# A change to a kernel

A Trainium2 kernel in Tile. Each change is traced through the code before it is run; then its result is given, and at the end why.

## The inputs

From the reference program:

~~~python
D_MODEL = 1024
BATCH = 1
SEQ = 512
DEPTH = 2
HEAD_DIM = 64
A_HEADS = 4
B_HEADS = 6
C_Q_HEADS = 6
C_KV_HEADS = 2
C_GROUP = C_Q_HEADS // C_KV_HEADS
A_W = A_HEADS * HEAD_DIM
B_W = B_HEADS * HEAD_DIM
C_W = C_Q_HEADS * HEAD_DIM
C_KV_W = C_KV_HEADS * HEAD_DIM
Q_BLOCK = 128
BAND_BLOCK = 128
SWA_WINDOW = 128
DILATED_PATTERNS = ((128, 1), (512, 4), (2048, 16))
ROPE_THETA = 10000.0
RMS_EPS = 1e-6
SPLIT_SIZES = (A_W, A_W, A_W, A_HEADS, A_W,
               B_W, B_W, B_W, B_W,
               C_W, C_KV_W, C_KV_W, C_W,
               D_MODEL, D_MODEL, D_MODEL)
IN_COLS = sum(SPLIT_SIZES)
N_MEM = 256
A_QK_DIM = 64
A_V_DIM = 2 * A_QK_DIM
A_QK_COLS = A_HEADS * 2 * A_QK_DIM
A_WIDTH = A_HEADS * A_V_DIM
POOL_WINDOWS = (2, 4, 8, 16)
POOL_GROUPS = len(POOL_WINDOWS)
POOL_GROUP_DIM = (D_MODEL // 2) // POOL_GROUPS
POOL_WIDTH = POOL_GROUPS * POOL_GROUP_DIM
EVEN_IN = 2 * A_QK_COLS + A_WIDTH + POOL_WIDTH
EVEN_MIX = A_WIDTH + POOL_WIDTH
X_HEADS = 4
def setup_inputs(seed=0):
    out = dict(first_inputs(seed))
    for name, value in second_inputs(seed + 1).items():
        if name != "x":
            out[name + "_2"] = value
    return out
def setup_inputs(seed=0):
    import zlib
    import numpy as np
    out = dict(_drawn_inputs(seed))
    spreads = {}
    factors = {'sinks': 8.0,
     'mem_norm_g_2': 8.0,
     'norm_xattn_g_2': 8.0,
     'final_norm_g_2': 7.882,
     'lambda_q1_2': 3.095,
     'lambda_k1_2': 8.0,
     'subln_g_2': 4.844,
     'norm_mlp_g_2': 2.921}
    for name, (base, spread) in spreads.items():
        noise = np.random.default_rng([zlib.crc32(name.encode()), seed]).standard_normal(out[name].shape)
        drawn = base * np.exp(spread * noise) if base else spread * noise
        out[name] = __import__('jax').numpy.asarray(drawn.astype(out[name].dtype))
    for name, factor in factors.items():
        out[name] = (out[name] * factor).astype(out[name].dtype)
    return out
~~~

## The kernel

This version passes the check below. Parts that the changes do not touch are left out, as marked.

~~~python
import math
from contextlib import ExitStack
import numpy as np
import concourse.bass as bass
import concourse.tile as tile
from concourse import mybir
from concourse._compat import with_exitstack
# ... lines 8 to 13 stand in the diff
PSUM = bass.MemoryType.PSUM
DRAM = bass.MemoryType.DRAM
P = 128
S = 512
D = 1024
# ... lines 19 to 27 stand in the diff
        self.acc = None
        self.hi, self.lo = [None] * KC, [None] * KC
    def chunk(self, k):
        kr, nc, n = self.kr, self.kr.nc, self.n
        xk = self.x[k]
        if self.g is not None:
            gk = self.g[:, k:k + 1]
            hi = kr.tl("xhi", F32R)
            lo = kr.tl("xlo", F32R)
            nc.scalar.activation(hi[:, :n], xk, AF.Identity, scale=gk)
# ... lines 38 to 47 stand in the diff
        self.steps = [self.per_token] + [self.per_row] * (row or square)
        self.keep_row, self.square = row, square
        self.kr.hooks = list(self.steps)
        return self
    def per_token(self):
        self._rs = self.kr.rstd_tm(self.acc, self.n, 1.0 / D)
    def per_row(self):
        kr, n = self.kr, self.n
        ps = kr.row_form(self._rs, n)
        self._RB = kr.tl("RB")
        kr.nc.scalar.copy(self._RB[:, :n], ps[:, :n])
        if self.square:
            self._RB2 = kr.tl("RB")
            kr.nc.vector.tensor_tensor(self._RB2[:, :n], self._RB[:, :n], self._RB[:, :n], op=ALU.mult)
    @property
    def rs(self):
# ... lines 64 to 67 left out
    def RB(self):
# ... lines 69 to 76 left out
class JointNorm(Norm):
    def __init__(self, kr, x, gf, g):
        both = kr.cpool.tile([P, KC], F32, name="g_joint")
        kr.nc.vector.tensor_tensor(both, gf, g, op=ALU.mult)
        super().__init__(kr, x, both)
        self.gf, self.acc2 = gf, None
    def chunk(self, k):
        kr, nc = self.kr, self.kr.nc
# ... lines 85 to 94 stand in the diff
        kr, nc = self.kr, self.kr.nc
        self.rs1 = kr.rstd_tm(self.acc, S, 1.0 / D)
        r2, rs = kr.sm(NT), kr.sm(NT)
        nc.vector.tensor_tensor(r2, self.rs1, self.rs1, op=ALU.mult)
        nc.vector.tensor_tensor(rs, self.rs1, kr.rstd_tm(self.acc2, S, 1.0 / D, r2), op=ALU.mult)
        self._rs = rs
    def per_row(self):
        kr, nc = self.kr, self.kr.nc
        super().per_row()
        ps = kr.row_form(self.rs1, S)
        RB = kr.tl("RB")
        nc.scalar.copy(RB, ps)
        for k in range(KC):
            nc.vector.scalar_tensor_tensor(self.x[k], self.x[k], self.gf[:, k:k + 1], RB, op0=ALU.mult, op1=ALU.mult)
class Kernel:
    def __init__(self, ctx, tc, t, out):
        self.ctx, self.tc, self.nc, self.t, self.out = ctx, tc, tc.nc, t, out
        self.pool = ctx.enter_context(tc.tile_pool(name="work", bufs=1))
        self.cpool = ctx.enter_context(tc.tile_pool(name="const", bufs=1))
        self.ps = ctx.enter_context(tc.tile_pool(name="ps", bufs=1, space=PSUM))
        self.dram = ctx.enter_context(tc.tile_pool(name="dram", bufs=1, space=DRAM))
        self.n = 0
        self.hooks = []
        self.ahead = []
    def tick(self):
        if self.hooks:
            self.hooks.pop(0)()
    def tl(self, tag, dt=F32, shape=(P, S)):
        self.n += 1
# ... lines 124 to 130 stand in the diff
    def const(self, name, dt=F32, pool=None):
        ap = self.t[name]
        c = (pool or self.cpool).tile(list(ap.shape), F32, name=f"c_{name}")
        self.nc.sync.dma_start(c, ap)
        if dt == F32:
            return c
        return self.recast(name, c, dt, pool)
    def recast(self, name, src, dt, pool=None):
        c = (pool or self.cpool).tile([src.shape[0], src.shape[1]], dt, name=f"cc_{name}")
        self.nc.vector.tensor_copy(c, src)
        return c
# ... lines 142 to 148 stand in the diff
        nc = self.nc
# ... lines 150 to 156 stand in the diff
        self.mhalf = self.cpool.tile([P, 4], F32, name="mhalf")
        nc.gpsimd.memset(self.mhalf, -0.5)
    def g(self, name):
        o, w = VEC[name]
        return self.vec[:, o:o + w]
    def load(self, ap):
        raw = self.tl("raw", F32, (P, D))
        self.nc.sync.dma_start(raw[:, :ap.shape[-1]], ap)
        return raw
    def unit(self, ap):
        nc, f = self.nc, ap.shape[-1]
        raw = self.ahead.pop(0) if self.ahead else self.load(ap)
        hi = self.tl("whi", F32R, (P, D))
        lo = self.tl("wlo", F32R, (P, D))
        nc.scalar.copy(hi[:, :f], raw[:, :f])
        nc.vector.tensor_tensor(lo[:, :f], raw[:, :f], hi[:, :f].bitcast(F32), op=ALU.subtract)
# ... lines 173 to 175 left out
        mm(ps, lh, rh, start=start, stop=False)
        mm(ps, lh, rl, start=False, stop=False)
        mm(ps, ll, rh, start=False, stop=stop)
    def fm_into(self, ps, hi, lo, xh, xl, ks, n=S, start=True, stop=True, w0=0):
        for i, k in enumerate(ks):
            c = slice((k - w0) * P, (k - w0 + 1) * P)
            self.mm3(ps[:, :n], hi[:, c], lo[:, c], xh[k][:, :n], xl[k][:, :n],
                     start and i == 0, stop and i == len(ks) - 1)
    def fm(self, ap, xh, xl, ks=tuple(range(KC)), n=S):
        hi, lo = self.unit(ap)
        ps = self.psum("acc")
        self.fm_into(ps, hi, lo, xh, xl, ks, n)
        self.tick()
        return ps
    def tm(self, aps, xh, xl, ncol, nt=NT, between=None):
        acc = [self.psum("acc") for _ in range(nt)]
        k = 0
        for u in range(aps.shape[0]):
            hi, lo = self.unit(aps[u])
            for j in range(2):
                c = slice(j * ncol, (j + 1) * ncol)
                for i in range(nt):
                    q = slice(i * P, (i + 1) * P)
                    self.mm3(acc[i][:, :ncol], xh[k][:, q], xl[k][:, q], hi[:, c], lo[:, c], k == 0, k == KC - 1)
# ... lines 200 to 204 left out
        return acc
    def split(self, src, tag_hi, tag_lo, scale=None, n=S):
# ... lines 207 to 211 left out
    def split_into(self, hi, lo, src, scale=None):
        nc = self.nc
        if scale is None:
            nc.scalar.copy(hi, src)
# ... lines 216 to 219 left out
    def rstd_tm(self, acc, n, scale, times=None):
        nc, nt = self.nc, n // P
        ps = self.psum("t")
        for i in range(nt):
            nc.tensor.matmul(ps[:, i:i + 1], acc[:, i * P:(i + 1) * P], self.ones[:, 0:1], start=i == 0, stop=i == nt - 1)
        v = self.sm(nt)
        if times is None:
            nc.vector.tensor_scalar(v, ps[:, :nt], scale, EPS, op0=ALU.mult, op1=ALU.add)
        else:
            nc.vector.scalar_tensor_tensor(v, ps[:, :nt], scale, times, op0=ALU.mult, op1=ALU.mult)
            nc.vector.tensor_scalar(v, v, EPS, None, op0=ALU.add)
        rs = self.sm(nt)
        nc.gpsimd.tensor_tensor(rs, v, self.mhalf[:, :nt], op=ALU.pow)
# ... lines 233 to 239 stand in the diff
        nc.tensor.matmul(ps[:, :n], self.ones, d[:, :n], start=True, stop=True)
        return ps
    def residual(self, k, ps, nm, scale=None):
        nc = self.nc
# ... lines 244 to 255 stand in the diff
        ps = self.psum("s")
        mm(ps[:, :n], qh[rows, q], kh[rows, :n], start=True, stop=False)
        mm(ps[:, :n], qh[rows, q], kl[rows, :n], start=False, stop=False)
        mm(ps[:, :n], ql[rows, q], kh[rows, :n], start=False, stop=False)
        ex = extra(i, n)
        for e, (lhsT, rhs, c) in enumerate(ex):
# ... lines 262 to 268 stand in the diff
    def causal_probs(self, *args):
        pr = []
        for i in range(NT):
            p, r = self.causal_tile(i, *args)
            self.normalise(p, P * (i + 1), r)
            pr.append(p)
# ... lines 275 to 277 left out
    def causal_pv(self, pr, vh, vl):
        nc = self.nc
        where = {}
        for grp in ((0,), (1, 3), (2,)):
            t = self.psum("t")
            o = 0
            for j in grp:
                where[j] = (len(where), o)
                for i in range(j, NT):
                    nc.tensor.transpose(t[:, o:o + P], pr[i][:, j * P:(j + 1) * P], self.ident)
                    o += P
            hi, lo = self.split(t[:, :o], "pth", "ptl", n=o)
            o = 0
            for j in grp:
                w = (NT - j) * P
                where[j] = (hi[:, o:o + w], lo[:, o:o + w])
                o += w
        ps = self.psum("o")
        for j in range(NT):
            hi, lo = where[j]
            self.mm3(ps[:, j * P:], vh(j), vl(j), hi, lo, j == 0, j == NT - 1)
        return ps
    def band_scores(self, rows, qh, ql, kh, kl, sink):
        nc, mm = self.nc, self.nc.tensor.matmul
        den, nm = self.sm(NT), self.sm(NT)
        pr, pss = [], []
        for i2 in range(2):
            ps = self.psum("s")
            pss.append(ps)
            for i in (2 * i2, 2 * i2 + 1):
                q = slice(i * P, (i + 1) * P)
# ... lines 309 to 311 left out
                mm(ps[:, o:e], qh[rows, q], kh[rows, k0:(i + 1) * P], start=True, stop=False)
                mm(ps[:, o:e], qh[rows, q], kl[rows, k0:(i + 1) * P], start=False, stop=False)
                mm(ps[:, o:e], ql[rows, q], kh[rows, k0:(i + 1) * P], start=False, stop=False)
                mm(ps[:, o:e], self.identB, self.bandB[:, (P if i == 0 else 0):], start=False, stop=True)
                nc.vector.tensor_reduce(nm[:, i:i + 1], ps[:, o:e], axis=AX.X, op=ALU.max, negate=True)
        nsk, sk = sink
        m = self.sm(NT)
        nc.vector.tensor_scalar(m, nm, nsk, None, op0=ALU.min)
        for i in range(NT):
# ... lines 321 to 327 stand in the diff
        nc.scalar.activation(es, m, AF.Exp, bias=sk)
        d2 = self.sm(NT)
        nc.vector.tensor_tensor(d2, den, es, op=ALU.add)
        r = self.sm(NT)
        nc.vector.reciprocal(r, d2)
        for i in range(NT):
# ... lines 334 to 338 left out
    def band_pv(self, pr, vh, vl):
# ... lines 340 to 343 left out
        got = {}
        for grp in ((0, 1), (2, 3)):
            t = self.psum("t")
            o = 0
            spans = []
            for j in grp:
                b = o
                for i in range(j, min(j + 2, NT)):
                    nc.tensor.transpose(t[:, o:o + P], blk(i, j), self.ident)
                    o += P
                spans.append((j, b, o))
            hi, lo = self.split(t[:, :o], "pth", "ptl", n=o)
            for j, b, e in spans:
                got[j] = (hi[:, b:e], lo[:, b:e])
        ps = self.psum("o")
        for c, j in enumerate((0, 2, 1, 3)):
            hi, lo = got[j]
            w = hi.shape[1]
            self.mm3(ps[:, j * P:j * P + w], vh(j), vl(j), hi, lo, c == 0, c == 3)
        return ps
# ... lines 364 to 372 stand in the diff
        return sz
# ... lines 374 to 388 stand in the diff
        nc.vector.scalar_tensor_tensor(raw, raw, scale, cc, op0=ALU.mult, op1=ALU.mult)
        nc.vector.scalar_tensor_tensor(sw, sw, scale, ss, op0=ALU.mult, op1=ALU.mult)
        nc.vector.tensor_tensor(raw, raw, sw, op=ALU.add)
        return self.split(raw, "qk", "qk")
    def gated(self, yt, ps, sz, r):
        rows = slice(64 * r, 64 * r + 64)
        self.nc.vector.tensor_tensor(yt[rows, :], ps[rows, :], sz[rows, :], op=ALU.mult)
    def first_layer(self, l, nm, nxt, cp):
        nc, t = self.nc, self.t
        wf, wa, wv = t["w_fm"][l], t["w_va"][l], t["w_vbc"][l]
        yh, yl = [None] * KC, [None] * KC
        def close(c, yt):
            yh[c], yl[c] = self.split(yt, "y", "y", scale=0.5)
        acc = self.tm(wa, nm.hi, nm.lo, 260)
        zf = self.sm(16)
        vah = [self.tl("mg", F32R) for _ in range(2)]
        val = [self.tl("mg", F32R) for _ in range(2)]
        for i in range(NT):
            rs = nm.rs[:, i:i + 1]
            nc.vector.scalar_tensor_tensor(zf[:, 4 * i:4 * i + 4], acc[i][:, 256:260], rs, self.bf[:, 4 * l:4 * l + 4],
                                           op0=ALU.mult, op1=ALU.add)
            c = slice(256 * (i % 2), 256 * (i % 2) + 256)
            self.split_into(vah[i // 2][:, c], val[i // 2][:, c], acc[i][:, :256], rs)
        def decay():
            az, e, lg, lf = self.sm(16), self.sm(16), self.sm(16), self.sm(16)
            nc.vector.scalar_tensor_tensor(az, zf, -1.0, zf, op0=ALU.mult, op1=ALU.min)
            nc.scalar.activation(e, az, AF.Exp)
# ... lines 416 to 422 stand in the diff
            crow = self.tl("RB", F32R)
            nc.vector.tensor_copy(crow, self.zero.to_broadcast([P, S]))
            for o in (0, 64):
                nc.scalar.copy(crow[o:o + 4, :], ps[0:4, :])
                nc.vector.tensor_tensor(crow[o + 32:o + 36, :], ps[0:4, :], crow[0:4, :].bitcast(F32), op=ALU.subtract)
            return crow
        for p in range(2):
            qh, ql = self.qk_plain(wf[p], nm, 0.125)
            kh, kl = self.qk_plain(wf[2 + p], nm, 1.0)
# ... lines 432 to 451 stand in the diff
        vbh, vbl = [], []
        for i in range(NT):
            hi, lo = self.split(acc[i], "mg", "mg", scale=nm.rs[:, i:i + 1])
            vbh.append(hi)
            vbl.append(lo)
        for p in range(3):
# ... lines 458 to 468 stand in the diff
        kh, kl = self.qk_rope(wf[18], nm, 1.0, cc, ss)
# ... lines 470 to 476 stand in the diff
                pr = self.band_scores(slice(64 * r, 64 * r + 64), qh, ql, kh, kl, sink)
# ... lines 478 to 494 stand in the diff
                if b == 0:
                    nc.vector.scalar_tensor_tensor(m, ths[b], 1.0, ps, op0=ALU.add, op1=ALU.mult)
                else:
                    nc.vector.scalar_tensor_tensor(ths[b], ths[b], 1.0, ps, op0=ALU.add, op1=ALU.mult)
                    nc.vector.tensor_tensor(m, m, ths[b], op=ALU.add)
# ... lines 500 to 513 stand in the diff
                nm.chunk(k)
            nm.finish()
            self.joint = JointNorm(self, self.x, self.g("final_norm_g"), self.g("norm_mix0"))
            self.zero = cp.tile([P, 1], F32, name="zero")
# ... lines 518 to 528 stand in the diff
            nc.sync.dma_start(self.sink, t["sinks"].to_broadcast([P, 12]))
            self.nsink = cp.tile([P, 12], F32, name="nsink")
            nc.vector.tensor_scalar(self.nsink, self.sink, -1.0, None, op0=ALU.mult)
            for l in range(2):
                nxt = Norm(self, self.x, self.g("norm_g1")) if l == 0 else self.joint
                self.first_layer(l, nm, nxt, cp)
                nm = nxt.finish()
        return nm
    def second_block(self, nm):
        nc, t = self.nc, self.t
        for l in range(2):
            nxt = Norm(self, self.x, self.g(f"norm_x{l}"))
            mem = (self.even if l == 0 else self.odd)(nm, nxt)
            nm = nxt.finish(row=False)
            nxt = Norm(self, self.x, self.g(f"norm_mlp{l}"))
            self.cross(l, nm, nxt, mem)
            nm = nxt.finish(square=True)
            nxt = Norm(self, self.x, self.g("norm_mix1") if l == 0 else None)
            self.mlp(l, nm, nxt)
# ... lines 548 to 578 stand in the diff
            c = slice(M * (k % 2), M * (k % 2) + M)
            self.split_into(hi[:, c], lo[:, c], m[:, :M])
            mh.append(hi[:, c])
            ml.append(lo[:, c])
        return mh, ml
    def mem_values(self, l, g, mem, between=None):
        acc = self.tm(self.t["xv"][l, g], *mem, 512, nt=2, between=between)
# ... lines 586 to 592 stand in the diff
            nc.vector.tensor_tensor(lv[:, 128 * i:128 * i + 64], lv[:, 128 * i:128 * i + 64],
                                    lv[:, 128 * i + 64:128 * i + 128], op=ALU.mult)
            nc.vector.tensor_reduce(sc[:, i:i + 1], lv[:, 128 * i:128 * i + 64], axis=AX.X, op=ALU.add)
        e = self.sm(2)
        nc.scalar.activation(e, sc, AF.Exp)
        nl = self.cpool.tile([P, 1], F32, name="nlam")
        nc.vector.tensor_tensor(nl, e[:, 1:2], e[:, 0:1], op=ALU.subtract)
        nc.vector.tensor_scalar(nl, nl, -init, None, op0=ALU.add)
        return nl
    def even_prep(self):
        nc, t = self.nc, self.t
        init = 0.8 - 0.6 * math.exp(-0.3 * 0)
# ... lines 605 to 622 stand in the diff
        nlam, sg, bd = self.nlam, self.sg, self.bd
        acc = self.tm(t["ab_v"], nm.hi, nm.lo, 512)
        vh, vl = [], []
        for i in range(NT):
            hi, lo = self.split(acc[i], "mg", "mg", scale=nm.rs[:, i:i + 1])
            vh.append(hi)
            vl.append(lo)
        yh, yl = [None] * KC, [None] * KC
# ... lines 631 to 637 stand in the diff
        def probs(h):
            qh, ql, kh, kl, th, tl = proj[h]
            ex = lambda i, n: [(self.flipR, th[:, S - n:], 0), (self.flipR, tl[:, S - n:], 0)]
# ... lines 641 to 647 stand in the diff
                pr.append(p1)
            return pr
# ... lines 650 to 656 stand in the diff
        def subln(h, o, rs):
            ps = self.row_form(rs, S)
            nc.vector.scalar_tensor_tensor(o, o, sg, ps, op0=ALU.mult, op1=ALU.mult)
            yh[h], yl[h] = self.split(o, "y", "y")
        def pool_in(g):
            w = 2 << g
            ps = self.fm(wf[8 + g], nm.hi, nm.lo)
            u = self.pad()
# ... lines 665 to 674 stand in the diff
            nc.vector.tensor_tensor(p[:, :w - 1], ed, u[:, 16:15 + w], op=ALU.subtract)
            return self.split(p, "y", "y")
        def pool_out(g, ph, pl):
            hi, lo = self.unit(t["pool_w"][g])
            ps = self.psum("acc")
            self.mm3(ps, hi[:, :P], lo[:, :P], ph, pl, True, True)
            yh[4 + g], yl[4 + g] = self.split(ps, "y", "y", scale=self.g("pool_scale")[:, g:g + 1])
        project(0)
        for h in range(4):
# ... lines 684 to 686 left out
            pooled = [pool_in(g) for g in ((), (0,), (1,), (2, 3))[h]]
            o, sq = values(h, pr)
            for g, pair in zip(((), (0,), (1,), (2, 3))[h], pooled):
                pool_out(g, *pair)
            subln(h, o, self.rstd_tm(sq, S, 1.0 / P))
        mem = self.mem_halves("mg")
# ... lines 693 to 701 stand in the diff
        nc, t = self.nc, self.t
        wf = t["conv_fm"]
        cw = self.g("conv_w")
# ... lines 705 to 717 stand in the diff
                                               op0=ALU.mult, op1=ALU.add)
            ps = self.fm(wf[n], nm.hi, nm.lo)
            nc.vector.tensor_tensor(y, y, nm.RB, op=ALU.mult)
            nc.vector.tensor_tensor(y, y, ps, op=ALU.mult)
            hi, lo = self.split(y, "y", "y")
            yh.append(hi)
            yl.append(lo)
        mem = self.mem_halves("mg")
        for n in range(KC):
            self.residual(n, self.fm(t["conv_out"][n], yh, yl), nxt)
        return mem
    def cross(self, l, nm, nxt, mem):
        nc, t, mm = self.nc, self.t, self.nc.tensor.matmul
        M = 256
        rs16 = None
        mh, ml = mem
        yh, yl = [None] * KC, [None] * KC
        for h in range(4):
            if h % 2 == 0:
                v = self.mem_values(l, h // 2, mem)
            q = []
            kh, kl = self.tl("qk", F32R), self.tl("qk", F32R)
            for d in range(2):
                n = 2 * h + d
                q.append(self.split(self.fm(t["xq"][l, n], nm.hi, nm.lo), "qk", "qk"))
                ps = self.fm(t["xk"][l, n], mh, ml, n=M)
                self.split_into(kh[:, M * d:M * d + M], kl[:, M * d:M * d + M], ps[:, :M])
            if rs16 is None:
                rs16 = self.sm(NT)
                nc.vector.tensor_scalar(rs16, nm.rs, 1.0 / 16.0, None, op0=ALU.mult)
            den, nx, b = self.sm(NT), self.sm(NT), self.sm(NT)
            pr = []
            for i2 in range(2):
                ps = self.psum("s")
                for i in (0, 1):
                    qs = slice((2 * i2 + i) * P, (2 * i2 + i + 1) * P)
                    for d in range(2):
                        ks = slice(M * d, M * d + M)
                        self.mm3(ps[:, M * i:M * i + M], q[d][0][:, qs], q[d][1][:, qs], kh[:, ks], kl[:, ks],
                                 d == 0, d == 1)
                c = slice(2 * i2, 2 * i2 + 2)
# ... lines 759 to 765 stand in the diff
                                         scale=rs16[:, a:a + 1], accum_out=den[:, a:a + 1])
                pr.append(p)
            r = self.sm(NT)
            nc.vector.reciprocal(r, den)
            for a in range(NT):
                ps_ = pr[a // 2][:, M * (a % 2):M * (a % 2) + M]
                nc.vector.tensor_scalar(ps_, ps_, r[:, a:a + 1], None, op0=ALU.mult)
            pt = []
            for j in range(2):
                tp = self.psum("t")
                for a in range(NT):
                    o = M * (a % 2) + P * j
                    nc.tensor.transpose(tp[:, a * P:(a + 1) * P], pr[a // 2][:, o:o + P], self.ident)
                pt.append(self.split(tp, "pth", "ptl"))
            for d in range(2):
                ps = self.psum("o")
                c = slice(M * (h % 2) + P * d, M * (h % 2) + P * d + P)
# ... lines 783 to 785 left out
        for n in range(KC):
            self.residual(n, self.fm(t["xo"][l, n], yh, yl), nxt)
    def mlp(self, l, nm, nxt):
        nc, t = self.nc, self.t
        for part in range(2):
# ... lines 791 to 797 stand in the diff
                ah.append(hi)
                al.append(lo)
            for n in range(KC):
                ps = self.psum("acc")
                for q in range(2):
# ... lines 803 to 807 left out
def body(ctx, tc, t, out):
    kr = Kernel(ctx, tc, t, out)
    nc = tc.nc
    BUFS["cs"] = 2
    kr.vec = kr.const("vec")
    kr.x = []
    for k in range(KC):
        xk = kr.cpool.tile([P, S], F32, name=f"x{k}")
# ... lines 816 to 821 left out
    if STOP == 1:
        for k in range(KC):
            nc.sync.dma_start(out[k], kr.x[k])
        return
    kr.p2 = ctx.enter_context(tc.tile_pool(name="second", bufs=1))
    kr.second_block(nm)
STOP = 0
def _fm(w):
    k, n = w.shape
    return np.ascontiguousarray(w.reshape(k // P, P, n // P, P).transpose(2, 1, 0, 3)).reshape(n // P, P, k)
def _tm(w):
    k, n = w.shape
    return np.ascontiguousarray(w.reshape(k // 256, 2, P, n).transpose(0, 2, 1, 3)).reshape(k // 256, P, 2 * n)
def _col(v):
    return np.ascontiguousarray(v.reshape(-1, P).T)
def _bucket(n):
    small = n < 16
    nf = np.maximum(n, 1).astype(np.float32)
    large = 16 + (np.log(nf / np.float32(16)) / np.float32(math.log(8.0)) * np.float32(16)).astype(np.int32)
    return np.where(small, n, np.minimum(large, 31))
def _shape_tables():
    r = np.arange(P)
    c = {}
# ... lines 845 to 862 stand in the diff
    co, si = np.cos(ang).T, np.sin(ang).T
    c["rope_c"] = np.concatenate([co, co, co, co], 0).astype(np.float32)
    c["rope_s"] = np.concatenate([-si, si, -si, si], 0).astype(np.float32)
    b = _bucket(511 - np.arange(S))
    oh = np.zeros((32, S), np.float32)
    oh[b, np.arange(S)] = 1.0
    c["onehot"] = oh
    return c
def _layout(i):
    a = {k: np.asarray(v) for k, v in i.items()}
    t = _shape_tables()
    t["x"] = np.ascontiguousarray(a["x"][0].T).reshape(KC, P, S)
    t["mem"] = np.ascontiguousarray(a["mem_2"][0].T).reshape(KC, P, 256)
# ... lines 876 to 889 left out
    t["b_forget"] = a["b_forget"].reshape(1, 8)
    t["sinks"] = a["sinks"].reshape(1, 12)
# ... lines 892 to 896 left out
    t["rel_bias"] = a["rel_bias_2"]
    t["lams"] = np.concatenate([a[f"lambda_{n}_2"][0] for n in ("q1", "k1", "q2", "k2")]).reshape(1, 256)
# ... lines 899 to 905 left out
    t["w2"] = np.stack([np.ascontiguousarray(
        w.reshape(4, KC, P, KC, P).transpose(3, 0, 2, 1, 4)).reshape(KC, 4, P, D) for w in a["mlp_w2_2"]])
    vec = dict(norm_g0=_col(a["norm_g"][0]), norm_g1=_col(a["norm_g"][1]), final_norm_g=_col(a["final_norm_g"]),
# ... lines 909 to 914 left out
               inv=np.tile(np.float32(1) / np.arange(1, 17, dtype=np.float32), (P, 1)))
# ... lines 916 to 921 left out
def kernel(**inputs):
# ... lines 923 to 932 left out
    out = nc.dram_tensor("out_0_dram", (KC, P, S), _mybir.dt.from_np(np.dtype("float32")), kind="ExternalOutput").ap()
# ... lines 934 to 936 left out
    got = r.results[0]["out_0_dram"]
    return np.ascontiguousarray(got.reshape(D, S).T).reshape(1, S, D)
~~~

## The check

Each version is built for the chip and then run in the instruction-level simulator with its race detector on. The run must end, and the outputs must be finite and agree with the reference within bounds. A version can fail by a data race, a semaphore race, a deadlock, NaN or inf, wrong values, a read of memory that it has not written, or a refusal by the build. The simulator fills memory that was never written with NaN and refuses most reads of bytes that still belong to an earlier tile. Tile gives a tile its slot at its first write; tiles of one tag take their slots in the order in which the code first writes them, while other ready work may be reordered; a deadlock over slots is found when the kernel is built.

## Change 1, to the kernel above

~~~diff
--- before.py
+++ after.py
@@ -8,6 +8,7 @@
 F32 = mybir.dt.float32
 F32R = mybir.dt.float32r
 BF16 = mybir.dt.bfloat16
+F16 = mybir.dt.float16
 AF = mybir.ActivationFunctionType
 ALU = mybir.AluOpType
 AX = mybir.AxisListType
@@ -19,9 +20,9 @@
 KC = D // P
 NT = S // P
 EPS = 1e-6
-NEG = -1e30
-BUFS = dict(raw=3, whi=2, wlo=2, xhi=8, xlo=8, y=16, mg=16, qk=8, P=4, pth=2, ptl=2, tmp=6,
-            sz=2, RB=2, small=16)
+NEG = -(2.0 ** 100)
+BUFS = dict(raw=2, whi=2, wlo=2, xhi=8, xlo=8, y=16, mg=16, qk=8, P0=2, P1=2, P2=2, P3=2, pth=2, ptl=2,
+            gt=4, yt=1, nt=3, sz=2, RB=2, small=16, wide=5)
 class Norm:
     def __init__(self, kr, x, g, n=S):
         self.kr, self.x, self.g, self.n = kr, x, g, n
@@ -38,10 +39,10 @@
             nc.vector.scalar_tensor_tensor(lo[:, :n], xk, gk, hi[:, :n].bitcast(F32), op0=ALU.mult, op1=ALU.subtract)
             self.hi[k], self.lo[k] = hi, lo
         if self.acc is None:
-            self.acc = kr.tl("tmp")
+            self.acc = kr.tl("nt")
             nc.scalar.activation(self.acc[:, :n], xk, AF.Square)
         else:
-            sq = kr.tl("tmp")
+            sq = kr.tl("nt")
             nc.scalar.activation(sq[:, :n], xk, AF.Square)
             nc.vector.tensor_tensor(self.acc[:, :n], self.acc[:, :n], sq[:, :n], op=ALU.add)
     def finish(self, row=True, square=False):
@@ -85,10 +86,10 @@
         super().chunk(k)
         gk = self.gf[:, k:k + 1]
         if self.acc2 is None:
-            self.acc2 = kr.tl("tmp")
+            self.acc2 = kr.tl("nt")
             nc.scalar.activation(self.acc2, self.x[k], AF.Square, scale=gk)
         else:
-            sq = kr.tl("tmp")
+            sq = kr.tl("nt")
             nc.scalar.activation(sq, self.x[k], AF.Square, scale=gk)
             nc.vector.tensor_tensor(self.acc2, self.acc2, sq, op=ALU.add)
     def per_token(self):
@@ -124,7 +125,8 @@
         return self.pool.tile(list(shape), dt, tag=tag, name=f"{tag}_{self.n}", bufs=BUFS[tag])
     def sm(self, w):
         self.n += 1
-        return self.pool.tile([P, 16], F32, tag="small", name=f"sm_{self.n}", bufs=BUFS["small"])[:, :w]
+        tag, full = ("small", 4) if w <= 4 else ("wide", 16)
+        return self.pool.tile([P, full], F32, tag=tag, name=f"sm_{self.n}", bufs=BUFS[tag])[:, :w]
     def psum(self, tag):
         self.n += 1
         return self.ps.tile([P, S], F32, tag=tag, name=f"ps_{tag}_{self.n}", bufs=dict(acc=4, s=2, t=1, o=1)[tag])
@@ -142,7 +144,7 @@
     def const_via_tmp(self, name, dt, pool=None):
         ap = self.t[name]
         n = ap.shape[1]
-        tmp = self.tl("tmp")
+        tmp = self.tl("gt")
         self.nc.sync.dma_start(tmp[:ap.shape[0], :n], ap)
         return self.recast(name, tmp[:ap.shape[0], :n], dt, pool)
     def consts(self):
@@ -150,7 +152,6 @@
         self.ident = self.const("ident")
         self.identR = self.recast("identR", self.ident, F32R)
         self.identB = self.recast("identB", self.ident, BF16)
-        self.causB = self.const_via_tmp("causal", BF16)
         self.flipR = self.const_via_tmp("flip", F32R)
         self.ones = self.cpool.tile([P, P], F32, name="ones")
         nc.vector.memset(self.ones, 1.0)
@@ -233,7 +234,7 @@
         return rs
     def row_form(self, rs, n):
         nc = self.nc
-        d = self.tl("tmp")
+        d = self.tl("nt")
         for i in range(n // P):
             nc.vector.tensor_scalar(d[:, i * P:(i + 1) * P], self.ident, rs[:, i:i + 1], None, op0=ALU.mult)
         ps = self.psum("t")
@@ -244,12 +245,12 @@
         if scale is None:
             nc.vector.tensor_tensor(self.x[k], self.x[k], ps, op=ALU.add)
         else:
-            t = self.tl("tmp")
+            t = self.tl("gt")
             nc.vector.tensor_tensor(t, ps, scale, op=ALU.mult)
             nc.vector.tensor_tensor(self.x[k], self.x[k], t, op=ALU.add)
         if nm is not None:
             nm.chunk(k)
-    def causal_tile(self, i, rows, qh, ql, kh, kl, extra, tag="P"):
+    def causal_tile(self, i, rows, qh, ql, kh, kl, extra, tag=None):
         nc, mm = self.nc, self.nc.tensor.matmul
         n = P * (i + 1)
         q = slice(i * P, (i + 1) * P)
@@ -262,7 +263,7 @@
             mm(ps[:, c:n], lhsT, rhs, start=False, stop=e == len(ex) - 1)
         nm, den, r = self.sm(1), self.sm(1), self.sm(1)
         nc.vector.tensor_reduce(nm, ps[:, :n], axis=AX.X, op=ALU.max, negate=True)
-        p = self.tl(tag)
+        p = self.tl(tag) if tag else self.tl(f"P{i}", F32, (P, n))
         nc.scalar.activation(p[:, :n], ps[:, :n], AF.Exp, bias=nm, accum_out=den)
         nc.vector.reciprocal(r, den)
         return p, r
@@ -321,7 +322,7 @@
             o = 2 * P * (i % 2) + (P if i == 0 else 0)
             e = 2 * P * (i % 2) + 2 * P
             if i % 2 == 0:
-                p = self.tl("P")
+                p = self.tl("P3")
                 pr.append(p)
             nc.scalar.activation(p[:, o:e], pss[i // 2][:, o:e], AF.Exp, bias=m[:, i:i + 1], accum_out=den[:, i:i + 1])
         es = self.sm(NT)
@@ -364,9 +365,9 @@
     def z_gate(self, ap, nm):
         nc = self.nc
         ps = self.fm(ap, nm.hi, nm.lo)
-        z = self.tl("tmp")
+        z = self.tl("gt")
         nc.vector.tensor_tensor(z, ps, nm.RB, op=ALU.mult)
-        th = self.tl("tmp")
+        th = self.tl("gt")
         nc.scalar.activation(th, z, AF.Tanh, scale=0.5)
         sz = self.tl("sz")
         nc.vector.scalar_tensor_tensor(sz, th, 1.0, z, op0=ALU.add, op1=ALU.mult)
@@ -374,15 +375,15 @@
     def qk_plain(self, ap, nm, scale):
         nc = self.nc
         ps = self.fm(ap, nm.hi, nm.lo)
-        q = self.tl("tmp")
+        q = self.tl("gt")
         nc.vector.scalar_tensor_tensor(q, ps, scale, nm.RB, op0=ALU.mult, op1=ALU.mult)
         return self.split(q, "qk", "qk")
     def qk_rope(self, ap, nm, scale, cc, ss):
         nc = self.nc
         ps = self.fm(ap, nm.hi, nm.lo)
-        raw = self.tl("tmp")
+        raw = self.tl("gt")
         nc.scalar.copy(raw, ps)
-        sw = self.tl("tmp")
+        sw = self.tl("gt")
         for b in range(4):
             o = b ^ 1
             nc.sync.dma_start(sw[32 * b:32 * b + 32, :], raw[32 * o:32 * o + 32, :])
@@ -416,7 +417,7 @@
             nc.scalar.activation(lg, e, AF.Ln, bias=1.0)
             nc.vector.scalar_tensor_tensor(lf, zf, 0.0, lg, op0=ALU.min, op1=ALU.subtract)
             ps = self.psum("acc")
-            tri = self.tl("tmp")
+            tri = self.tl("nt")
             nc.sync.dma_start(tri, t["tri"])
             for j in range(NT):
                 nc.tensor.matmul(ps[0:4, j * P:], lf[:, 4 * j:4 * j + 4], tri[:, :S - j * P], start=j == 0, stop=j == NT - 1)
@@ -432,20 +433,19 @@
             sz = self.z_gate(wf[4 + p], nm)
             if p == 0:
                 crow = decay()
-            yt = self.tl("tmp")
+            yt = self.tl("yt")
             for r in range(2):
-                h = 2 * p + r
                 rows = slice(64 * r, 64 * r + 64)
-                sel = self.sel[rows, h * P:(h + 1) * P]
+                sel = self.sel[rows, p * P:(p + 1) * P]
                 pr = self.causal_probs(
                     rows, qh, ql, kh, kl,
-                    lambda i, n: [(sel, crow[rows, :n], 0), (self.identB, self.causB, n - P)])
+                    lambda i, n: [(sel, crow[rows, :n], 0), (self.identB, self.bandB[:, P:], n - P)])
                 vc = lambda v: (lambda j: v[j // 2][:, 256 * (j % 2) + P * p:256 * (j % 2) + P * p + P])
                 self.gated(yt, self.causal_pv(pr, vc(vah), vc(val)), sz, r)
             close(p, yt)
         cc, ss = self.tl("cs"), self.tl("cs")
         for c, name in ((cc, "rope_c"), (ss, "rope_s")):
-            raw = self.tl("tmp")
+            raw = self.tl("gt")
             nc.sync.dma_start(raw, t[name])
             nc.vector.tensor_tensor(c, raw, nm.RB, op=ALU.mult)
         acc = self.tm(wv, nm.hi, nm.lo, 512)
@@ -458,11 +458,11 @@
             qh, ql = self.qk_rope(wf[6 + p], nm, 0.125, cc, ss)
             kh, kl = self.qk_rope(wf[9 + p], nm, 1.0, cc, ss)
             sz = self.z_gate(wf[12 + p], nm)
-            yt = self.tl("tmp")
+            yt = self.tl("yt")
             for r in range(2):
                 pr = self.causal_probs(
                     slice(64 * r, 64 * r + 64), qh, ql, kh, kl,
-                    lambda i, n: [(self.identR, self.mixh[:, S - n:], 0), (self.identR, self.mixl[:, S - n:], 0)])
+                    lambda i, n: [(self.identR, self.mixh[:, S - n:], 0), (self.identH, self.mixl[:, S - n:], 0)])
                 vc = lambda v: (lambda j: v[j][:, P * p:P * p + P])
                 self.gated(yt, self.causal_pv(pr, vc(vbh), vc(vbl)), sz, r)
             close(2 + p, yt)
@@ -470,7 +470,7 @@
         for p in range(3):
             qh, ql = self.qk_rope(wf[15 + p], nm, 0.125, cc, ss)
             sz = self.z_gate(wf[19 + p], nm)
-            yt = self.tl("tmp")
+            yt = self.tl("yt")
             for r in range(2):
                 h = 6 * l + 3 * r + p
                 sink = (self.nsink[:, h:h + 1], self.sink[:, h:h + 1])
@@ -478,17 +478,19 @@
                 vc = lambda v: (lambda j: v[j][:, 384:512])
                 self.gated(yt, self.band_pv(pr, vc(vbh), vc(vbl)), sz, r)
             close(5 + p, yt)
+        if l == 1:
+            self.hooks = self.mem_norm() + [self.even_prep]
         mh, ml = [], []
         for n in range(KC):
             ths = []
             for b in range(3):
                 ps = self.fm(wf[22 + 8 * b + n], nm.hi, nm.lo)
-                th = self.tl("tmp")
+                th = self.tl("gt")
                 nc.vector.tensor_tensor(th, ps, nm.RB, op=ALU.mult)
                 nc.scalar.activation(th, th, AF.Tanh, scale=0.5)
                 ths.append(th)
             hi, lo = self.unit(t["w_br"][l, n])
-            m = self.tl("tmp")
+            m = self.tl("yt")
             for b, ks in enumerate(((0, 1), (2, 3, 4), (5, 6, 7))):
                 ps = self.psum("acc")
                 self.fm_into(ps, hi, lo, yh, yl, ks)
@@ -500,14 +502,12 @@
             hi, lo = self.split(m, "mg", "mg", scale=0.5)
             mh.append(hi)
             ml.append(lo)
-        if l == 1:
-            self.mem_norm()
-            self.even_prep()
         for n in range(KC):
             self.residual(n, self.fm(t["w_out"][l, n], mh, ml), nxt)
     def first_block(self):
         nc, t = self.nc, self.t
         with self.tc.tile_pool(name="first", bufs=1) as cp:
+            self.p1 = cp
             self.n0 = self.pool
             nm = Norm(self, self.x, self.g("norm_g0"))
             for k in range(KC):
@@ -518,11 +518,12 @@
             nc.vector.memset(self.zero, 0.0)
             self.sel = self.const_via_tmp("sel", F32R, cp)
             self.bandB = self.const_via_tmp("band", BF16, cp)
-            m = self.tl("tmp")
+            m = self.tl("gt")
             nc.sync.dma_start(m, t["mix"])
             self.mixh = cp.tile([P, S], F32R, name="mixh")
-            self.mixl = cp.tile([P, S], F32R, name="mixl")
+            self.mixl = cp.tile([P, S], F16, name="mixl")
             self.split_into(self.mixh, self.mixl, m)
+            self.identH = self.recast("identH", self.ident, F16, cp)
             self.bf = cp.tile([P, 8], F32, name="bf")
             nc.sync.dma_start(self.bf, t["b_forget"].to_broadcast([P, 8]))
             self.sink = cp.tile([P, 12], F32, name="sink")
@@ -548,31 +549,38 @@
             nm = nxt.finish(square=l == 0)
         gf = self.g("final_norm_g2")
         for k in range(KC):
-            o = self.tl("tmp")
+            o = self.tl("gt")
             nc.vector.scalar_tensor_tensor(o, self.x[k], gf[:, k:k + 1], nm.RB, op0=ALU.mult, op1=ALU.mult)
             nc.sync.dma_start(self.out[k], o)
     def mem_norm(self):
         nc = self.nc
-        acc = self.tl("tmp")
-        for k in range(KC):
-            m = self.tl("tmp")
-            nc.sync.dma_start(m[:, :256], self.t["mem"][k])
-            if k == 0:
-                nc.scalar.activation(acc[:, :256], m[:, :256], AF.Square)
-            else:
-                nc.scalar.activation(m[:, :256], m[:, :256], AF.Square)
-                nc.vector.tensor_tensor(acc[:, :256], acc[:, :256], m[:, :256], op=ALU.add)
-        rs = self.rstd_tm(acc, 256, 1.0 / D)
-        ps = self.row_form(rs, 256)
-        self.RBm = self.cpool.tile([P, 256], F32, name="RBm")
-        nc.scalar.copy(self.RBm, ps[:, :256])
+        got = {}
+        def sums(ks):
+            for k in ks:
+                m = self.tl("cs")
+                nc.sync.dma_start(m[:, :256], self.t["mem"][k])
+                if k == 0:
+                    got["acc"] = self.tl("nt")
+                    nc.scalar.activation(got["acc"][:, :256], m[:, :256], AF.Square)
+                else:
+                    acc = got["acc"][:, :256]
+                    nc.scalar.activation(m[:, :256], m[:, :256], AF.Square)
+                    nc.vector.tensor_tensor(acc, acc, m[:, :256], op=ALU.add)
+        def per_token():
+            got["rs"] = self.rstd_tm(got["acc"], 256, 1.0 / D)
+        def per_row():
+            ps = self.row_form(got["rs"], 256)
+            self.RBm = self.cpool.tile([P, 256], F32, name="RBm")
+            nc.scalar.copy(self.RBm, ps[:, :256])
+        return [lambda: sums((0, 1)), lambda: sums((2, 3)), lambda: sums((4, 5)), lambda: sums((6, 7)),
+                per_token, per_row]
     def mem_halves(self, tag):
         nc, M = self.nc, 256
         mh, ml = [], []
         for k in range(KC):
             if k % 2 == 0:
                 hi, lo = self.tl(tag, F32R), self.tl(tag, F32R)
-            m = self.tl("tmp")
+            m = self.tl("cs")
             nc.sync.dma_start(m[:, :M], self.t["mem"][k])
             nc.vector.scalar_tensor_tensor(m[:, :M], m[:, :M], self.g("mem_norm_g")[:, k:k + 1], self.RBm,
                                            op0=ALU.mult, op1=ALU.mult)
@@ -586,7 +594,7 @@
         return [self.split(acc[j], "mg", "mg") for j in range(2)]
     def lam(self, init):
         nc = self.nc
-        lv = self.tl("tmp")
+        lv = self.tl("nt")
         nc.sync.dma_start(lv[:, :256], self.t["lams"].to_broadcast([P, 256]))
         sc, ds = self.sm(2), []
         for i in range(2):
@@ -605,18 +613,20 @@
         nlam = self.lam(init)
         sg = self.cpool.tile([P, 1], F32, name="sg")
         nc.vector.tensor_scalar(sg, self.g("subln_g"), 1.0 - init, None, op0=ALU.mult)
-        rb, oh, never = self.sm(4), self.tl("tmp"), self.tl("tmp")
-        nc.sync.dma_start(rb[0:32, :], t["rel_bias"])
+        rb, oh, never = self.p1.tile([32, 4], F32, name="rb"), self.tl("nt"), self.tl("nt")
+        nc.sync.dma_start(rb, t["rel_bias"])
         nc.sync.dma_start(oh[0:32, :], t["onehot"])
         nc.vector.memset(never[0:4, :P], NEG)
-        ps = self.psum("acc")
-        nc.tensor.matmul(ps[0:4, :], rb[0:32, :], oh[0:32, :], start=True, stop=True)
-        brow = self.tl("tmp")
-        nc.scalar.copy(brow[0:4, :], ps[0:4, :])
         bd = self.dram.tile([4, S + P], F32, name="bd")
-        nc.sync.dma_start(bd[:, :S], brow[0:4, :])
         nc.sync.dma_start(bd[:, S:], never[0:4, :P])
+        def rows():
+            ps = self.psum("t")
+            nc.tensor.matmul(ps[0:4, :], rb, oh[0:32, :], start=True, stop=True)
+            brow = self.tl("nt")
+            nc.scalar.copy(brow[0:4, :], ps[0:4, :])
+            nc.sync.dma_start(bd[:, :S], brow[0:4, :])
         self.nlam, self.sg, self.bd = nlam, sg, bd
+        self.hooks.insert(0, rows)
     def even(self, nm, nxt):
         nc, t = self.nc, self.t
         wf = t["ab_fm"]
@@ -631,7 +641,7 @@
         proj = {}
         def project(h):
             row = bd[h:h + 1, 0:1]
-            toe = self.tl("tmp")
+            toe = self.tl("nt")
             nc.sync.dma_start(toe, bass.AP(tensor=row.tensor, offset=row.offset, ap=[[1, P], [1, S]]))
             th, tl = self.split(toe, "cs", "cs")
             proj[h] = self.qk_plain(wf[h], nm, 0.125) + self.qk_plain(wf[4 + h], nm, 1.0) + (th, tl)
@@ -641,7 +651,7 @@
             pr = []
             for i in range(NT):
                 n = P * (i + 1)
-                p2, r2 = self.causal_tile(i, slice(64, 128), qh, ql, kh, kl, ex, "tmp")
+                p2, r2 = self.causal_tile(i, slice(64, 128), qh, ql, kh, kl, ex, "yt")
                 nc.vector.tensor_scalar(p2[:, :n], p2[:, :n], r2, nlam, op0=ALU.mult, op1=ALU.mult)
                 p1, r1 = self.causal_tile(i, slice(0, 64), qh, ql, kh, kl, ex)
                 nc.vector.scalar_tensor_tensor(p1[:, :n], p1[:, :n], r1, p2[:, :n], op0=ALU.mult, op1=ALU.add)
@@ -650,7 +660,7 @@
         def values(h, pr):
             vc = lambda v: (lambda j: v[j][:, P * h:P * h + P])
             ps = self.causal_pv(pr, vc(vh), vc(vl))
-            o, sq = self.tl("sz"), self.tl("tmp")
+            o, sq = self.tl("sz"), self.tl("nt")
             nc.scalar.activation(sq, ps, AF.Square)
             nc.vector.tensor_copy(o, ps)
             return o, sq
@@ -665,10 +675,10 @@
             nc.vector.tensor_tensor(u[:, 16:], ps, nm.RB, op=ALU.mult)
             s = u
             for e in range(g + 1):
-                s2 = self.pad()
+                s2 = self.pad("sz")
                 nc.vector.tensor_tensor(s2[:, 16:], s[:, 16:], s[:, 16 - (1 << e):16 + S - (1 << e)], op=ALU.add)
                 s = s2
-            p = self.tl("tmp")
+            p = self.tl("gt")
             nc.vector.scalar_tensor_tensor(p, s[:, 16:], 1.0 / w, u[:, 16:], op0=ALU.mult, op1=ALU.subtract)
             ed = self.sm(w - 1)
             nc.vector.tensor_tensor(ed, s[:, 16:15 + w], self.g("inv")[:, :w - 1], op=ALU.mult)
@@ -693,9 +703,9 @@
         for n in range(KC):
             self.residual(n, self.fm(t["ab_out"][n], yh, yl, ks=(4, 5, 0, 1, 2, 6, 7, 3)), nxt)
         return mem
-    def pad(self):
+    def pad(self, tag="pad"):
         self.n += 1
-        u = self.p2.tile([P, 16 + S], F32, tag="pad", name=f"pad_{self.n}", bufs=3)
+        u = (self.p2 if tag == "pad" else self.pool).tile([P, 16 + S], F32, tag=tag, name=f"pad_{self.n}", bufs=2)
         self.nc.vector.memset(u[:, :16], 0.0)
         return u
     def odd(self, nm, nxt):
@@ -705,13 +715,13 @@
         yh, yl = [], []
         for n in range(KC):
             ps = self.fm(wf[KC + n], nm.hi, nm.lo)
-            c = self.tl("tmp")
+            c = self.tl("gt")
             nc.scalar.copy(c, ps)
             ps = self.fm(wf[2 * KC + n], nm.hi, nm.lo)
             z = self.pad()
             nc.vector.tensor_tensor(c, c, nm.RB2, op=ALU.mult)
             nc.vector.tensor_tensor(z[:, 16:], ps, c, op=ALU.mult)
-            y = self.tl("tmp")
+            y = self.tl("gt")
             nc.scalar.activation(y, z[:, 14:14 + S], AF.Identity, scale=cw[:, n:n + 1])
             for tap in (1, 2):
                 nc.vector.scalar_tensor_tensor(y, z[:, 14 + tap:14 + tap + S], cw[:, KC * tap + n:KC * tap + n + 1], y,
@@ -759,7 +769,7 @@
                 nc.vector.tensor_reduce(nx[:, c], ps.rearrange("p (a b) -> p a b", a=2), axis=AX.X, op=ALU.max,
                                         negate=True)
                 nc.vector.tensor_tensor(b[:, c], nx[:, c], rs16[:, c], op=ALU.mult)
-                p = self.tl("P")
+                p = self.tl("P3")
                 for i in (0, 1):
                     a = 2 * i2 + i
                     nc.scalar.activation(p[:, M * i:M * i + M], ps[:, M * i:M * i + M], AF.Exp, bias=b[:, a:a + 1],
@@ -791,7 +801,7 @@
             ah, al = [], []
             for n in range(16):
                 ps = self.fm(t["w1"][l, 16 * part + n], nm.hi, nm.lo)
-                r = self.tl("tmp")
+                r = self.tl("gt")
                 nc.scalar.activation(r, ps, AF.Relu)
                 nc.vector.tensor_tensor(r, r, r, op=ALU.mult)
                 hi, lo = self.split(r, "y", "mg")
@@ -845,18 +855,17 @@
     c["ident"] = np.eye(P, dtype=np.float32)
     c["flip"] = np.ascontiguousarray(np.eye(P, dtype=np.float32)[::-1])
     dist = r[:, None] - r[None, :]
-    c["causal"] = np.where(dist >= 0, 0.0, NEG).astype(np.float32)
     c["band"] = np.concatenate([np.where(dist < 0, 0.0, NEG), np.where(dist >= 0, 0.0, NEG)], 1).astype(np.float32)
     dist = r[:, None] + 384 - np.arange(S)[None, :]
     cnt = (dist <= 128).astype(int) + (dist % 4 == 0) + (dist % 16 == 0)
     cnt = np.where(dist >= 0, cnt, 0)
     c["mix"] = np.where(cnt > 0, np.log(np.maximum(cnt, 1).astype(np.float64)), NEG).astype(np.float32)
     c["tri"] = (r[:, None] <= np.arange(S)[None, :]).astype(np.float32)
-    sel = np.zeros((P, 4, P), np.float32)
+    sel = np.zeros((P, 2, P), np.float32)
     for h in range(4):
-        for o in (0, 32, 64, 96):
-            sel[o + h, h] = -1.0
-    c["sel"] = sel.reshape(P, 4 * P)
+        for o in (0, 32):
+            sel[64 * (h % 2) + o + h, h // 2] = -1.0
+    c["sel"] = sel.reshape(P, 2 * P)
     pos = np.arange(S, dtype=np.float32)
     inv = np.float32(10000.0) ** (-np.arange(0, 64, 2, dtype=np.float32) / np.float32(64))
     ang = (pos[:, None] * inv[None, :]).astype(np.float32)
~~~

### Trace

1. The diff, hunk by hunk.
- `F16` is added. `NEG` goes from -1e30 to -(2^100).
- `BUFS`: raw 3→2; `P` becomes P0..P3 (2 each); `tmp` (6) becomes gt=4, yt=1, nt=3; wide=5 is added.
- `Norm`/`JointNorm`: acc, acc2, sq move to nt.
- `sm`: w≤4 uses small [P,4], otherwise wide [P,16].
- `const_via_tmp` uses gt; `causB` is removed.
- `row_form` d→nt; `residual` t→gt.
- `causal_tile`: p is `P{i}` of shape (P,n); band p→P3.
- `z_gate`, `qk_plain`, `qk_rope`→gt; `tri`→nt.
- Layer A: `yt` tag, `sel` indexed by p, `bandB[:, P:]` replaces `causB`.
- Layer B: `identH` against `mixl`; yt tags.
- `l == 1`: hooks = six `mem_norm` steps + `even_prep`; th→gt, m→yt; the direct calls are removed.
- `first_block`: `p1`, `mixl` in F16, `identH`.
- `mem_norm`: m→cs, acc→nt; `mem_halves` m→cs; `lam` lv→nt.
- `even_prep`: rb in p1, oh/never/brow nt, `rows` hook on PSUM "t".
- `even`: toe, sq→nt, p2→yt, s2→`pad("sz")`, p→gt; `pad` bufs 2.
- `odd`, `cross`, `mlp`: gt, P3.
- Host: `causal` dropped, `sel` is [P,2P].

2. Is the low half of `mix` finite in fp16? `split_into(self.mixh, self.mixl, m)` starts with `nc.scalar.copy(hi, src)` into F32R; the low half's line is left out, while `unit` shows the pattern `raw - hi`. For masked entries src = -2^100, a power of two, which survives any mantissa rounding, so lo = 0. With -1e30 the remainder would be far above 65504; the new `NEG` removes that. Other entries are 0, ln 2 and ln 3. Their remainder is at most about 2^-9 even for an 8-bit hi, and fp16 keeps it to about 2^-20 absolute, or 2^-24 when subnormal. The score error is near 1e-6 at most.

3. Operand legality of `mm(ps[:, c:n], identH, mixl[...])`. Both operands are fp16 in SBUF and the output is fp32 PSUM. The passing group already mixes an F32R pair with a BF16 pair (`identB`, `causB`), each pair matched within itself, and the new pair is matched too. `identH` is written by `recast` in `first_block` before any layer runs. `mixl` is written by a subtract into SBUF, so the 4-byte write rule of PSUM is not involved. Whether the builder has a check on an fp16 output the Trainium skill does not say; an elementwise subtract accumulates nothing.

4. Masks. `band[:, P:]` is `where(dist >= 0, 0, NEG)`, the old `causal` table, shape [128,128]. 2^100 is exact in bf16. A score near -1.27e30 minus a finite maximum gives exp = 0, and every row keeps its diagonal.

5. `sel`. Head h=2p+r reads rows 64r..64r+63, block p.
- h=0: rows 0, 32, block 0.
- h=1: rows 65, 97, block 0.
- h=2: rows 2, 34, block 1.
- h=3: rows 67, 99, block 1.
`crow` holds hi of head h at o+h and lo at o+32+h for o in (0,64), so each head gets its own two rows, as before. Width 256 fits the gt tile.

6. nt (3 slots) in the norms. `Norm`: acc plus one sq at a time. `JointNorm` at k≥1: acc, acc2 and one transient sq, and each sq dies at its add: 3 slots. After `finish`, tick 1 runs `per_token`, which reads acc and acc2. Tick 2 runs `per_row` with d twice. In `even`, `tm` precedes `project(0)`, and the tick lines of `tm` are left out. It fits either way.

7. Hooks in layer 1's merge loop. `fm` ticks three times per n, so 24 ticks. Ticks 1–4 are `sums`, 5 `per_token`, 6 `per_row`, 7 `even_prep`, which is popped before it runs and inserts `rows`; tick 8 (n=2, b=1) runs `rows`. All lie inside `first_block`'s `with`, so `rb` in `p1` is written and read while the pool is open. The earlier hooks of `nm` were popped long before, since `nm.RB` was used throughout the layer. `self.joint` has no acc until the `residual` loop, so nt is otherwise empty. `RBm`, `nlam`, `sg` and `bd` are first read in `second_block`.

8. nt slots in those hooks. acc dies at tick 5 and d at tick 6. Tick 7 takes lv (dies at the second reduce), oh and never: 3. `never` dies at `dma_start(bd[:, S:], ...)`. Tick 8 needs brow while only oh is certainly live, so a slot comes free. `rows` uses "t" (1 slot) after `row_form`'s tile was copied to `RBm`. `bd[:, :S]` and `bd[:, S:]` are disjoint and both written, and Tile tracks the DRAM tile for the `toe` read exactly as before.

9. cs (2 slots). `cc` and `ss` are last read by the final `qk_rope` of layer C, which precedes the merge loop, so `sums` gets both slots; each m dies at its add. In `mem_halves` the last th/tl pair died in `probs(3)`. In `even`, `project(h+1)` may wait on `probs(h)`, which the diff does not alter.

10. gt (4) and yt (1). Merge loop: three th live, m in yt; m of n+1 waits for the `split` of m of n, which needs nothing later. `yt` is first written in `gated`, after the previous `close`. In `probs`, p2 of i+1 waits for the combine of i, which needs only p1 in `P{i}`. `qk_rope`, `z_gate` and `odd` each hold two gt tiles.

11. P tags. P0..P3 are 128..512 wide, matching `p[:, :n]` and `pr[i][:, j*P:(j+1)*P]` with j≤i. `band_scores` and `cross` each hold two P3 tiles, freed by transposes that precede the next head's. For the causal heads, two slots per tag allow two heads' probabilities at once, more than the old four tiles.

12. wide (5). zf, az, e, lg, lf are five tiles, which fit even if all are live. `ed` has width 1, 3 (small) and 7, 15 (wide). small keeps 16 slots with fewer users.

13. sz (2) with `pad("sz")`. For g=3: u in pad, then four s2 tiles; each add reads s and writes s2, two live. The third s2 waits for the first, whose last reader is the second add. Is `o` live then? Order per h: `pool_in`, `values`, `subln`. `o` of h-1 dies in `subln(h-1)`, coded before `pool_in` of h, and the last s dies at `p` and `ed` before `values` writes `o`. With g=0, u is read as s at `15:15+S`: column 15 is inside its memset columns, the rest is written through `u[:, 16:]`. "pad" holds only u, or z in `odd`. The tag is sized to the larger 528 columns, and both calls give bufs 2.

14. Space per partition. Freed: raw 4 KiB, tmp 12, P 8, causal 0.25, sel 1, mixl 1, pad 2.06, small up to 0.75. Added: gt/yt/nt 16, P0..P3 2×(0.5+1+1.5+2)=10, identH 0.25, sz 0.125, wide 0.3. `sel`, `mixl` and `identH` lie in the pool `first` and pad in `second`, which are not open together, so about 27 KiB at most is freed at a time, against 26.7 added while `first` is open and 26.4 while `second` is. `raw=2` depends on how deep `self.ahead` is filled; those lines are left out.

15. Weighing. No printed line shows an over-subscribed tag, an unwritten read or a changed value. The riskiest new access is the fp16 write and matmul read of `mixl`, closed by `NEG = -(2.0 ** 100)`, which leaves a zero remainder. Next come the exactly full tags nt and sz, closed in steps 6, 8 and 13. Left-out lines on `ahead` and `tm` leave some room for a slot deadlock. The forecast is a pass.

Verdict before the run: it passes the check (chance of passing: 77 in 100).

### Result

The version passed the check.

## Why change 1 passed

A near version produced NaN or inf:

~~~text
NonfiniteError: mixl_177 has 8128 nonfinite elements, 49.609375%
~~~

From that version to this one:

~~~diff
--- before.py
+++ after.py
@@ -21,5 +21,5 @@
 NT = S // P
 EPS = 1e-6
-NEG = -1e30
+NEG = -(2.0 ** 100)
 BUFS = dict(raw=2, whi=2, wlo=2, xhi=8, xlo=8, y=16, mg=16, qk=8, P0=2, P1=2, P2=2, P3=2, pth=2, ptl=2,
             gt=4, yt=1, nt=3, sz=2, RB=2, small=16, wide=5)
~~~

The exposed place is `self.mixl`, now `F16`, filled by `self.split_into(self.mixh, self.mixl, m)` with the low half of `mix`. That line is left out; `unit` prints the pattern, source minus its F32R copy. Masked entries of `mix` hold `NEG`.

The rule comes from the code and the number format, not from a skill page: the remainder must fit fp16, whose largest finite value is 65504. `NEG = -(2.0 ** 100)` is a power of two, so the F32R copy keeps it exactly and the remainder is 0.

The near version differs only in `NEG = -1e30`. That value has a long mantissa, so even a tiny relative rounding leaves a remainder far beyond fp16. The message counts 8128 nonfinite elements at 49.609375%, which is 8128 of 16384, a 128×128 view. That fits `self.mixl[:, S - n:]` at n = 128. There `dist` runs from -127 to 127, and only `dist < 0` is masked: 127·128/2 = 8128. The instruction is not named; it is likely the `identH` matmul of the first causal tile.

The original kernel also had `-1e30`, but its `mixl` was F32R, which has the range for that remainder. How F32R rounds on the chip: not run.

The trace in hindsight. One detail is false, and its conclusion stands: step 9 says that each `m` of `sums` dies at its add, but at k = 0 no add reads `m`, and it dies at the `AF.Square` activation into `got["acc"]`. Step 2 decided it, naming both the zero remainder and the overflow under `-1e30`; the near version's message confirms the overflow. Step 2 inferred the left-out low-half line from `unit`, and its "8-bit hi" was a guess at F32R precision. Step 6 could not see the left-out tick lines of `tm` and argued that nt fits either way; step 14 left open the unseen depth of `self.ahead`. The pass settles, for the build and the simulator, that nt=3, sz=2, yt=1 and raw=2 do not deadlock, that space suffices, and that the builder accepts the fp16 output doubted in step 3. It settles nothing about the chip.

To carry over. When the low half of a hi/lo split moves to fp16, compute the remainder for the largest entries of the source, mask constants included. It must fit fp16's range; a power-of-two constant leaves a zero remainder.
